# A change to a kernel

A Trainium2 kernel in raw Bass. Each change is traced through the code before it is run; then its result is given, and at the end why.

## The inputs

From the reference program:

~~~python
D_MODEL = 1024
BATCH = 1
SEQ = 512
DEPTH = 2
WINDOWS = (128, 512, 2048)
DILATIONS = (1, 4, 16)
N_GROUPS = 3
HEADS_PER_GROUP = 8
HEAD_DIM = 128
N_ATTN_HEADS = N_GROUPS * HEADS_PER_GROUP
ATTN_OUT_WIDTH = HEADS_PER_GROUP * HEAD_DIM
QKV_WIDTH = N_GROUPS * 3 * HEADS_PER_GROUP * HEAD_DIM
NUM_BUCKETS = 32
MAX_DISTANCE = 2048
LRU_WIDTH = D_MODEL
LRU_BLOCKS = 4
LRU_BLOCK_WIDTH = LRU_WIDTH // LRU_BLOCKS
LRU_CONV_WIDTH = 4
LRU_C = 8.0
D_FF = 3 * D_MODEL
FFN_CONV_WIDTH = 3
RMS_EPS = 1e-6
NEG_INF = -1e30
N_ATTN_LAYERS = (DEPTH + 1) // 2
N_LRU_LAYERS = DEPTH // 2
HEAD_DIM_2 = 64
Q_BLOCK = 128
ROPE_THETA = 10000.0
EPS = 1e-6
NSA_HEADS = 8
NSA_KV_GROUPS = 2
NSA_CMP_LEN = 32
NSA_CMP_STRIDE = 16
NSA_CMP_HIDDEN = 128
NSA_SEL_LEN = 64
NSA_SEL_TOPK = 16
NSA_WINDOW = 512
FORCE_SCORE = 1e9
NSA_WIDTH = NSA_HEADS * HEAD_DIM_2
NSA_KV_WIDTH = NSA_KV_GROUPS * HEAD_DIM_2
FOX_HEADS = 8
FOX_WIDTH = FOX_HEADS * HEAD_DIM_2
MEM_LEN = 256
MEM_HEADS = 4
N_BRANCH = 3
def setup_inputs(seed=0):
    out = dict(first_inputs(seed))
    for name, value in second_inputs(seed + 1).items():
        if name != "x":
            out[name + "_2"] = value
    return out
def setup_inputs(seed=0):
    import zlib
    import numpy as np
    out = dict(_drawn_inputs(seed))
    spreads = {}
    factors = {'lru_ga_b': 8.0,
     'lru_gx_b': 8.0,
     'mem_2': 2.729,
     'norm_g_2': 6.051,
     'mem_norm_g_2': 8.0,
     'nsa_q_norm_2': 8.0,
     'nsa_k_norm_2': 8.0,
     'cmp_pe_k_2': 8.0,
     'cmp_w1_k_2': 3.739,
     'cmp_w2_k_2': 3.663,
     'cmp_pe_v_2': 8.0,
     'fox_q_norm_2': 8.0,
     'fox_k_norm_2': 8.0,
     'mem_q_norm_2': 8.0,
     'mem_k_norm_2': 8.0}
    for name, (base, spread) in spreads.items():
        noise = np.random.default_rng([zlib.crc32(name.encode()), seed]).standard_normal(out[name].shape)
        drawn = base * np.exp(spread * noise) if base else spread * noise
        out[name] = __import__('jax').numpy.asarray(drawn.astype(out[name].dtype))
    for name, factor in factors.items():
        out[name] = (out[name] * factor).astype(out[name].dtype)
    return out
~~~

## The kernel

This version passes the check below. Parts that the changes do not touch are left out, as marked.

~~~python
from contextlib import ExitStack
import numpy as np
import concourse.bass as bass
from concourse import mybir
F32 = mybir.dt.float32
F32R = mybir.dt.float32r
BF16 = mybir.dt.bfloat16
I32 = mybir.dt.int32
ACT = mybir.ActivationFunctionType
ALU = mybir.AluOpType
AX_X = mybir.AxisListType.X
P = 128
T = 512
D = 1024
DC = D // P
TT = T // P
FC = 3 * D // P
NEG = -1.0e30
SLOTS = 3
# ... lines 20 to 24 left out
HD = 64
M = 256
MT = M // P
CMP_L, CMP_S = 32, 16
NC = T // CMP_S - 1
LAYER_COLS = 2 * DC + 9 + 2 * CMP_L + P + HD
C_NORM, C_MEMNORM, C_GAINS, C_PE, C_W2 = 0, DC, 2 * DC, 2 * DC + 9, 2 * DC + 9 + 2 * CMP_L
G_NSA_Q, G_CMP_K, G_SEL_K, G_WIN_K, G_FOX_Q, G_FOX_K, G_MEM_Q, G_MEM_K, G_FOX_BIAS = range(9)
# ... lines 33 to 38 stand in the diff
        self.sem, self.n, self.value, self.counted, self.engine = sem, 0, {}, False, None
    def on(self, instruction, key=None, by=1):
        instruction.then_inc(self.sem, by)
        if not self.counted:
            assert self.engine in (None, instruction.name), "events of one semaphore come from one engine"
            self.engine = instruction.name
        self.n += by
        self.value[key] = self.n
        return self.sem, self.n
    def __getitem__(self, key):
        return self.sem, self.value[key] if self.counted else 1
class Signals:
    def __init__(self, nc, ctx):
        self.every = []
        def new(name):
            self.every.append(Signal(ctx.enter_context(nc.semaphore(name))))
            return self.every[-1]
        self.unit_loaded = [new(f"unit_loaded_{s}") for s in range(SLOTS)]
        self.gains_loaded, self.ident_loaded = new("gains_loaded"), new("ident_loaded")
        self.x_loaded = [new(f"x_loaded_{k}") for k in range(DC // 2)]
        self.lru_loaded, self.taps_loaded = new("lru_cols_loaded"), new("taps_loaded")
        self.bias_loaded = [new(f"bias_loaded_{s}") for s in range(2)]
# ... lines 61 to 67 stand in the diff
        self.weighted, self.rows_turned = new("values_weighted"), new("rows_turned")
        self.rotated, self.compressed = new("rotated"), new("compressed")
        self.hi_done, self.squared = new("hi_done"), new("squared")
        self.wide_ready, self.bank_copied = new("factor_wide_ready"), new("bank_copied")
        self.exponentials, self.turned_out = new("exponentials_done"), new("turned_copied_out")
        self.rows_out, self.act_step = new("rows_copied_out"), new("function_applied")
# ... lines 74 to 76 left out
        self.evicted, self.residual_added = new("bank_evicted"), new("residual_added")
        self.squares_added, self.dve_step = new("squares_added"), new("vector_step_done")
        self.biased, self.maximum, self.normalized = new("logits_biased"), new("maximum_found"), new("rows_normalized")
        self.stored, self.roped = new("output_stored"), new("roped")
        self.prepared, self.gate_rows, self.short_turned_out = new("layer_prepared"), new("gate_rows_ready"), new("short_turned_copied_out")
# ... lines 82 to 92 left out
class Area:
    def __init__(self, nc, at):
        self.nc, self.at = nc, at
    def take(self, name, shape, dt=F32):
        size = 2 if dt == BF16 else 4
        for n in shape[1:]:
            size *= n
        step = 512 if size >= 512 else 32
        self.at = -(-self.at // step) * step
        t = self.nc.alloc_sbuf_tensor_at(name, shape, dt, offset=self.at)
        self.at += -(-size // 32) * 32
        return t
# ... lines 105 to 113 left out
    def __init__(self, name, src, gain, hi, lo, sq, r, n_tiles=TT, banks=(7, 6), heads=False):
        self.name, self.src, self.gain, self.hi, self.lo, self.sq, self.r = name, src, gain, hi, lo, sq, r
# ... lines 116 to 120 left out
class Core:
    def __init__(self, nc, ctx, t):
        self.nc, self.t, self.s = nc, t, Signals(nc, ctx)
        self.bank = [ctx.enter_context(nc.psum_tensor(f"bank{b}", [P, T], F32)) for b in range(8)]
        a = Area(nc, 1152)
        self.w_raw = [a.take(f"w_raw{s}", [P, D]) for s in range(SLOTS)]
        self.w_hi = [a.take(f"w_hi{s}", [P, D], F32R) for s in range(SLOTS)]
        self.w_lo = [a.take(f"w_lo{s}", [P, D], F32R) for s in range(SLOTS)]
# ... lines 129 to 139 left out
        self.hi, self.lo = a.take("in_hi", [P, DC, T], F32R), a.take("in_lo", [P, DC, T], F32R)
        self.y, self.acc = a.take("out_y", [P, DC, T]), a.take("out_squares", [P, T])
        self.sq = [a.take(f"square{j}", [P, T]) for j in range(2)]
# ... lines 143 to 166 left out
    def block_two(self, at):
# ... lines 168 to 177 left out
        self.w1 = flat[:, 0:CMP_L * P]
        self.xw = flat[:, CMP_L * P:CMP_L * (P + 2 * NC)].rearrange("p (l n) -> p l n", l=CMP_L)
# ... lines 180 to 189 stand in the diff
        self.mem_scale, self.mem_minus = a.take("mem_scale", [P, 4 * TT]), a.take("mem_minus", [P, 4 * TT])
        a.at = -(-a.at // 512) * 512
        late = a.at
        self.fb = a.take("fox_base_head", [P, 8, T], BF16)
# ... lines 194 to 200 stand in the diff
        ropes = a.at
# ... lines 202 to 215 stand in the diff
        a = Area(self.nc, 195072)
        self.ml, self.mh, self.mem = a.take("mem_lo", [P, DC, M], F32R), a.take("mem_hi", [P, DC, M], F32R), a.take("mem_in", [P, DC, M])
        a = Area(self.nc, 195072)
        self.z_sq = [a.take(f"z_square{j}", [P, T]) for j in range(DC)]
        a = Area(self.nc, 195072)
        self.fox_v, self.fox_k, self.fox_q = (a.take(n, [P, 4, T]) for n in ("fox_v", "fox_k", "fox_q"))
        a = Area(self.nc, 195072 + 2 * 4 * T * 4)
        fox_hi = a.take("fox_o_hi", [P, 4, T], F32R)
        a = Area(self.nc, -(-inner // 512) * 512)
        nsa_hi, mem_hi = a.take("nsa_o_hi", [P, 4, T], F32R), a.take("mem_o_hi", [P, 4, T], F32R)
        self.o_hi = [nsa_hi, fox_hi, mem_hi]
# ... lines 227 to 234 stand in the diff
        self.uh, self.ul = a.take("u_hi", [P, DC, T], F32R), a.take("u_lo", [P, DC, T], F32R)
        assert a.at <= 195072, a.at
    def gain(self, kind, layer):
# ... lines 238 to 255 left out
    for layer in range(2):
# ... lines 257 to 261 left out
    for layer in range(2):
# ... lines 263 to 268 left out
def pe_unit(pe, c, key, jobs):
    assert c.order[c.u] == key, (c.order[c.u], key)
    hi, lo = c.w_hi[c.u % SLOTS], c.w_lo[c.u % SLOTS]
    pe.wait_ge(*c.s.unit_split[c.u])
    for out, tiles, start, stop in jobs:
        for n, (tile, rh, rl) in enumerate(tiles):
# ... lines 275 to 277 left out
            last = pe.matmul(out, lo[:, w], rh, start=False, stop=stop and n == len(tiles) - 1)
# ... lines 279 to 283 left out
def pe_project(pe, c, key, out, hi, lo, k0=0, start=True, stop=True):
    pe_unit(pe, c, key, [(out, [(k, hi[:, k0 + k, :], lo[:, k0 + k, :]) for k in range(DC)], start, stop)])
def pe_together(pe, c, keys, outs, hi, lo, ready):
    first = c.u
    assert c.order[first:first + len(keys)] == keys
    for k in range(DC):
# ... lines 290 to 292 left out
        for u, out in enumerate(outs):
            if k == 0:
                pe.wait_ge(*c.s.unit_split[first + u])
# ... lines 296 to 298 left out
            last = pe.matmul(out, wl[:, w], hi[:, k, :], start=False, stop=k == DC - 1)
# ... lines 300 to 326 left out
def pe_post_begin(pe, c, name):
# ... lines 328 to 330 left out
    pe.wait_ge(*c.s.factor_found["post", name])
    pe_spread(pe, c, c.bank[6], c.narrow[0], TT, ("post", name))
def act_norm_chunk(act, c, z, k):
    c.s.hi_done.on(act.activation(z.hi[:, k, :], z.src[:, k, :], ACT.Copy, scale=z.gain[:, k:k + 1]), (z.name, k))
    if k >= len(z.sq):
        act.wait_ge(*c.s.tokens_summed[z.name, k - len(z.sq)])
# ... lines 337 to 344 left out
def dve_rsqrt(dve, c, r, ss, tmp, scale, factor=None):
    m, a = tmp
    step = c.s.dve_step
# ... lines 348 to 357 left out
    for turn in range(3):
# ... lines 359 to 363 left out
        last = dve.scalar_tensor_tensor(r, a, 1.5, r, ALU.add, ALU.mult)
        if turn < 2 or factor is not None:
            d = step.on(last)
    if factor is not None:
        dve.wait_ge(*d)
        last = dve.tensor_tensor(r, r, factor[0], ALU.mult)
# ... lines 370 to 382 left out
def dve_post_begin(dve, c, name, gain):
    dve.wait_ge(*c.s.tokens_summed["post", name])
    r, m, a = [b[:, 0:TT] for b in c.narrow]
    c.s.factor_found.on(dve_rsqrt(dve, c, r, c.bank[7][:, 0:TT], (m, a), 1.0 / D), ("post", name))
    dve.wait_ge(*c.s.factor_spread["post", name])
    dve_post_scale(dve, c, name, gain, 0)
def dve_post_scale(dve, c, name, gain, k):
    c.s.dve_step.on(dve.scalar_tensor_tensor(c.sq[k % 2][:, :], c.y[:, k, :], gain[:, k:k + 1], c.bank[6][:, :], ALU.mult, ALU.mult), (name, k))
# ... lines 391 to 400 stand in the diff
        act_norm_chunk(act, c, z, k)
    act_norm_wide(act, c, z)
def dve_norm_start(dve, c, z, post=None, gain=None):
    if post:
# ... lines 405 to 414 left out
def pe_out(pe, c, name, keys, hi, lo, banks, pieces=1, ready=None, begun=0):
# ... lines 416 to 422 left out
def act_out(act, c, name, keys, banks, pieces=1):
    for n in range(DC):
        b = c.bank[banks[n % len(banks)]]
        act.wait_ge(*c.s.unit_multiplied[keys[n * pieces + pieces - 1]])
# ... lines 427 to 460 left out
def pe_values_one(pe, c, a, r):
# ... lines 462 to 464 left out
    if r == 0 and a:
        pe.wait_ge(*c.s.stored["attn", a - 1])
    rows = [c.v[s][0][:, j, :] for j in range(TT)] + [c.v[s][1][:, r, :], c.v[s][2][:, r, :]]
# ... lines 468 to 528 left out
def act_attention_one(act, c, z):
    for h in range(HEADS):
# ... lines 531 to 534 left out
        for j in range(9):
            if h == 0 and j == 0:
                act_norm_start(act, c, z, lambda k: c.s.x_loaded[k // 2]["all"])
            if h == HEADS - 1 and j == 0:
                act.wait_ge(*c.s.prepared["decay"])
# ... lines 540 to 560 left out
def dve_softmax_one(dve, c, a, r):
    w, st, bias = c.logit[r % 2], c.stat[r % 2], c.bias[a % 2]
    dve.wait_ge(*c.s.logits_ready[a, r])
# ... lines 564 to 567 left out
    dve_step = c.s.dve_step
# ... lines 569 to 592 left out
        for j, (kind, g) in enumerate(KINDS):
# ... lines 594 to 627 left out
    c.s.act_step.on(act.activation(e, e, ACT.Exp, scale=-1.0), name)
def dve_log_sigmoid(dve, c, out, v, w, name, key):
    e, z2, p = w
    step = c.s.dve_step
    dve.wait_ge(*c.s.act_step[name])
# ... lines 633 to 659 left out
def dve_decay(dve, c):
# ... lines 661 to 664 left out
    dve.wait_ge(*c.s.dve_step["decay"])
    c.s.prepared.on(dve.tensor_scalar(c.rate[:, :], c.rate[:, :], 8.0, None, ALU.mult), "rate")
def pe_ffn(pe, c, layer, z, post):
    pe_post_begin(pe, c, post)
    pe_norm_start(pe, c, z, [("up", layer, 0, 0), ("up", layer, 0, 1), ("up", layer, 1, 0)])
    for n in range(FC):
        for half in range(2):
            if 2 * n + half < 3:
                continue
            if n >= 3:
                pe.wait_ge(*c.s.evicted["up", layer, n - 3, half])
            pe_project(pe, c, ("up", layer, n, half), c.bank[2 * (n % 3) + half][:, :], z.hi, z.lo)
    def ready(q):
# ... lines 678 to 684 stand in the diff
            w = c.taps[:, 8 * FC * layer + 8 * n + 4 * half:8 * FC * layer + 8 * n + 4 * half + 4]
            act.wait_ge(*c.s.evicted["up", layer, n, half])
# ... lines 687 to 689 left out
        act.wait_ge(*c.s.dve_step["conv", layer, n, 0])
        c.s.act_step.on(act.activation(c.cg[s][:, :], c.cg[s][:, :], ACT.Gelu_apprx_tanh), ("gelu", layer, n))
        act.wait_ge(*c.s.dve_step["gated", layer, n])
# ... lines 693 to 699 left out
def dve_ffn(dve, c, layer, z, post, post_gain):
    dve_norm_start(dve, c, z, post, post_gain)
    d = None
    for n in range(FC):
        s = n % 3 % 2
        for half, buf in ((0, c.cg[s]), (1, c.cv[s])):
            raw = c.raw[half]
            w = c.taps[:, 8 * FC * layer + 8 * n + 4 * half:8 * FC * layer + 8 * n + 4 * half + 4]
            dve.wait_ge(*c.s.unit_multiplied["up", layer, n, half])
            if n:
                dve.wait_ge(*c.s.dve_step["conv", layer, n - 1, half])
            c.s.evicted.on(dve.tensor_tensor(raw[:, :], c.bank[2 * (n % 3) + half][:, :], z.wide, ALU.mult), ("up", layer, n, half))
            dve.wait_ge(*c.s.act_step["conv", layer, n, half])
# ... lines 713 to 715 left out
        dve.wait_ge(*c.s.act_step["gelu", layer, n])
        dve.wait_ge(*c.s.dve_step["conv", layer, n, 1])
# ... lines 718 to 725 left out
def pe_lru(pe, c, z, post):
    pe_post_begin(pe, c, post)
    pe_norm_start(pe, c, z, [("lru_in", n) for n in range(3)])
    for n in range(3, DC):
        pe.wait_ge(*c.s.evicted["lru_in", n - 3])
        pe_project(pe, c, ("lru_in", n), c.bank[n % 3][:, :], z.hi, z.lo)
    for b in range(4):
        banks = [c.bank[4 * ((b + 1) % 2) + q] for q in range(4)]
        pe.wait_ge(*c.s.lo_done["lru", 2 * b + 1, "conv"])
        if b == 1:
            pe.wait_ge(*c.s.evicted["lru_in", DC - 1])
        if b >= 2:
            pe.wait_ge(*c.s.act_step["gate", b - 2])
        pe_unit(pe, c, ("lru_gates", b), [(banks[q][:, :], [(2 * q + k, c.sh[:, 2 * b + k, :], c.sl[:, 2 * b + k, :]) for k in range(2)], True, True)
                                          for q in range(4)])
    pe.wait_ge(*c.s.act_step["gate", 3])
# ... lines 742 to 747 left out
    pe_out(pe, c, "lru_out", [("lru_out", n) for n in range(DC)], c.sh, c.sl, (0, 1, 2, 3), begun=2)
def act_lru_parts(act, c, n):
# ... lines 750 to 756 stand in the diff
        c.s.act_step.on(act.activation(c.xb[:, n, :], c.lru_raw[n % 2][:, :], ACT.Identity, scale=w[:, 3:4], bias=w[:, 4:5]), ("conv", n))
        if n >= 1:
# ... lines 759 to 777 left out
    for ch in range(DC):
        act.wait_ge(*c.s.dve_step["root", ch])
# ... lines 780 to 783 left out
    for ch in range(DC):
        act.wait_ge(*c.s.dve_step["gated", ch])
# ... lines 786 to 793 left out
def dve_lru(dve, c, z, post, post_gain):
    dve_norm_start(dve, c, z, post, post_gain)
    step = c.s.dve_step
    for n in range(DC):
        raw, w = c.lru_raw[n % 2], c.lru[:, 8 * n:8 * n + 8]
        dve.wait_ge(*c.s.unit_multiplied["lru_in", n])
        if n >= 2:
            dve.wait_ge(*step["conv", n - 2, 3])
        c.s.evicted.on(dve.tensor_tensor(raw[:, :], c.bank[n % 3][:, :], z.wide, ALU.mult), ("lru_in", n))
        if n >= 1:
            dve_lru_parts(dve, c, n - 1)
        dve.wait_ge(*c.s.act_step["conv", n])
# ... lines 806 to 811 left out
    for ch in range(DC):
        dve.wait_ge(*c.s.act_step["gate_x", ch])
        step.on(dve.tensor_tensor(c.gx[:, ch, :], c.gx[:, ch, :], c.xb[:, ch, :], ALU.mult), ("gated_x", ch))
    for ch in range(DC):
        dve.wait_ge(*c.s.act_step["decay", ch])
# ... lines 817 to 823 left out
    for ch in range(DC):
        if ch < DC // 2:
            dve_lru_gb(dve, c, z, ch)
        dve.wait_ge(*c.s.act_step["sqrt", ch])
# ... lines 828 to 832 left out
    for ch in range(DC):
        dve.wait_ge(*c.s.act_step["gelu", ch])
# ... lines 835 to 840 left out
    def __init__(self, m, kind, dst, gain=None, heads=2, memory=False):
        self.m, self.kind, self.dst, self.gain, self.heads, self.memory = m, kind, dst, gain, heads, memory
        self.n = M if memory else T
        self.tiles = self.n // P
        self.turn, self.group, self.at = 0, None, None
class Group:
    def __init__(self, c, which, every, col):
        self.of = [every[m] for m in which]
        self.heads, self.tiles, self.memory = self.of[0].heads, self.of[0].tiles, self.of[0].memory
        self.w, self.last, self.col = self.heads * self.tiles, which[-1], col
        self.cols = self.w * len(which)
        self.r = c.group_r[col // 64][:, 0:self.cols]
        for i, s in enumerate(self.of):
# ... lines 854 to 860 stand in the diff
        for m in (2 * n, 2 * n + 1):
# ... lines 862 to 882 left out
    if s and s.kind in ("q", "k"):
# ... lines 884 to 900 left out
def pe_projections(pe, c, layer):
    z, zm = c.layer_norm(layer), c.memory_norm(layer)
    every, groups = slots(c)
    compressed, memory = pe_compressed(pe, c, layer), pe_memory(pe, c, zm)
    c.free = {b: None for b in range(8)}
    pe_norm_start(pe, c, z, [("z", layer, m) for m in range(3)])
    for m in range(SLOTS_TWO + 1):
        if m < SLOTS_TWO:
            s = every[m]
            if m >= 3:
# ... lines 911 to 914 left out
                hi, lo = (zm.hi, zm.lo) if s.memory else (z.hi, z.lo)
# ... lines 916 to 923 left out
def pe_later(pe, c, layer, what, s):
    if what == "sums":
        pe.wait_ge(*c.s.squared["ep", layer, s.m])
# ... lines 927 to 934 left out
    elif what == "spread":
        pe.wait_ge(*(c.s.widened[layer, s.m] if s.heads == 2 else c.s.factor_found["ep", layer, s.group.last]))
# ... lines 937 to 942 left out
    elif what == "rope":
        pe.wait_ge(*(c.s.stored["ep", layer, s.m] if s.kind == "k" else c.s.bank_copied["z", layer, s.m] if s.kind == "q" else c.s.evicted["z", layer, s.m]))
# ... lines 945 to 954 left out
    elif what == "gates":
        pe.wait_ge(*c.s.act_step["gates", layer])
# ... lines 957 to 961 left out
def act_projections(act, c, layer):
    z, zm = c.layer_norm(layer), c.memory_norm(layer)
    every, groups = slots(c)
# ... lines 965 to 971 stand in the diff
    for m in range(SLOTS_TWO + 1):
# ... lines 973 to 987 left out
def act_widen(act, c, layer, s):
    act.wait_ge(*c.s.factor_found["ep", layer, s.group.last])
    if s.m >= 25:
        act.wait_ge(*c.s.factor_spread["ep", layer, s.m - 2])
    r = s.group.r[:, s.at:s.at + s.group.w]
    c.s.widened.on(act.activation(c.ep_wide[s.m % 2][:, :].rearrange("p (h d) -> p h d", d=HD), r.unsqueeze(2).to_broadcast([P, 2 * s.tiles, HD]), ACT.Copy), (layer, s.m))
def act_epilogue(act, c, layer, s, every):
    bank = c.bank[s.m % 4]
    if s.kind in ("q", "k"):
        act.wait_ge(*c.s.unit_multiplied["z", layer, s.m])
        gain = c.cols[:, layer, C_GAINS + s.gain:C_GAINS + s.gain + 1]
        c.s.bank_copied.on(act.activation(s.dst, bank[:, 0:s.n], ACT.Copy, scale=gain), ("z", layer, s.m))
        if s.turn >= 2:
            act.wait_ge(*c.s.tokens_summed["ep", layer, two_turns_back(every, s).m])
# ... lines 1002 to 1007 left out
def dve_projections(dve, c, layer):
    z, zm = c.layer_norm(layer), c.memory_norm(layer)
    every, groups = slots(c)
    compressed, memory, forget = dve_compressed(dve, c, layer), dve_memory(dve, c, layer, zm), dve_forget(dve, c, layer)
# ... lines 1012 to 1041 left out
def dve_epilogue(dve, c, layer, s, every, z):
    bank = c.bank[s.m % 4]
    if s.kind in ("q", "k"):
        return
    dve.wait_ge(*c.s.unit_multiplied["z", layer, s.m])
    if s.kind == "rows":
        if s.turn >= 2:
            dve.wait_ge(*c.s.rows_turned[layer, two_turns_back(every, s).m])
        last = dve.tensor_tensor(c.ep_vt[s.turn % 2][:, 0:s.n], bank[:, 0:s.n], z.wide, ALU.mult)
    elif s.kind == "gates":
        dve.tensor_tensor(c.gs[0:32, :], bank[0:32, :], z.wide[0:32, :], ALU.mult)
        last = dve.tensor_tensor(c.fr[F_ROW:P, :], bank[F_ROW:P, :], z.wide[F_ROW:P, :], ALU.mult)
    else:
        last = dve.tensor_tensor(s.dst, bank[:, :], z.wide, ALU.mult)
    c.s.evicted.on(last, ("z", layer, s.m))
def dve_later(dve, c, layer, what, s, z):
    if what == "factors":
        dve_group_factors(dve, c, layer, s, z)
    elif what == "spread":
        dve.wait_ge(*c.s.factor_spread["ep", layer, s.m])
        dve.wait_ge(*c.s.bank_copied["z", layer, s.m])
        c.s.stored.on(dve.tensor_tensor(s.dst, s.dst, c.bank[6][:, 0:s.n], ALU.mult), ("ep", layer, s.m))
    elif what == "rope":
        dve.wait_ge(*c.s.rotated[layer, s.m])
        if s.m:
            dve.wait_ge(*c.s.roped[layer, 0 if s.m == 3 else s.m - 1])
# ... lines 1068 to 1074 stand in the diff
def dve_group_factors(dve, c, layer, g, z):
    step, count = c.s.dve_step, len(g.of)
    dve.wait_ge(*c.s.tokens_summed["ep", layer, g.last])
    dve.wait_ge(*c.s.prepared[z.name])
# ... lines 1079 to 1097 left out
    d = c.s.factor_found.on(dve.tensor_tensor(split(r), split(r), f, ALU.mult), ("ep", layer, g.last))
# ... lines 1099 to 1120 left out
    _, layer = z.name
# ... lines 1122 to 1143 left out
def pe_compress(pe, c, layer, which):
    yield
    b = c.bank[5]
    pe.wait_ge(*c.s.prepared["xw", layer, which])
# ... lines 1148 to 1153 left out
def pe_compressed(pe, c, layer):
    cb, w2 = c.bank[5], c.cols[:, layer, C_W2:C_W2 + P + HD]
    yield from pe_compress(pe, c, layer, 0)
    pe.wait_ge(*c.s.act_step["cmp", layer, 0])
# ... lines 1158 to 1160 left out
    pe.wait_ge(*c.s.squared["cmp", layer])
# ... lines 1162 to 1165 left out
    pe.wait_ge(*c.s.prepared["cmp_wide", layer])
# ... lines 1167 to 1170 left out
    pe.wait_ge(*c.s.act_step["cmp", layer, 1])
# ... lines 1172 to 1175 left out
def act_compress(act, c, layer, which):
    yield
    act.wait_ge(*c.s.compressed[layer, which])
    if which:
        act.wait_ge(*c.s.compressed[layer, "keys"])
    c.s.act_step.on(act.activation(c.hid[:, :], c.bank[5][:, 0:2 * NC], ACT.Silu), ("cmp", layer, which))
    yield
def act_compressed(act, c, layer):
    cb = c.bank[5]
    yield from act_compress(act, c, layer, 0)
    act.wait_ge(*c.s.compressed[layer, 0])
    c.s.w1_loaded.on(act.dma_start(c.w1, c.t["cmp_w1"][2 * layer + 1]), (layer, 1), 16)
# ... lines 1188 to 1194 stand in the diff
    yield
    yield from act_compress(act, c, layer, 1)
    act.wait_ge(*c.s.compressed[layer, "values"])
    c.s.bank_copied.on(act.activation(c.cmp_v[:, :], cb[0:NC, 0:P], ACT.Copy), ("cmp", layer))
def dve_compress(dve, c, layer, which):
# ... lines 1200 to 1203 left out
    else:
        dve.wait_ge(*c.s.roped[layer, 0])
        dve.wait_ge(*c.s.dve_step["blank", layer])
    for g in range(2):
        rows = slice(g * HD, (g + 1) * HD)
# ... lines 1209 to 1215 left out
def dve_compressed(dve, c, layer):
    yield from dve_compress(dve, c, layer, 0)
    yield
    dve.wait_ge(*c.s.tokens_summed["cmp", layer])
# ... lines 1220 to 1222 left out
    c.s.prepared.on(dve.tensor_copy(c.cmp_wide[:, :].rearrange("p (h d) -> p h d", d=HD), nar[0].unsqueeze(2).to_broadcast([NC, 2, HD])), ("cmp_wide", layer))
    yield
# ... lines 1225 to 1231 stand in the diff
    lo, hi, top = slice(F_ROW, P), slice(F_ROW + 32, P), slice(F_ROW, F_ROW + 32)
    raw, rest, acc = c.fr, w[1], w[2]
# ... lines 1234 to 1266 left out
        d = step.on(dve.tensor_scalar(c.fb[:, h, :], c.fox_base[:, :], k[:, K_SEL + h:K_SEL + h + 1], None, ALU.mult), ("fox_base", layer, h))
        yield
# ... lines 1269 to 1275 stand in the diff
        self.index = self.t = None
def tasks_of(layer):
# ... lines 1278 to 1283 left out
            for pair in zip(tile(n, a), tile(n, b)):
                out += pair
# ... lines 1286 to 1293 stand in the diff
TAIL_MERGE = {144: (0, 1), 145: (1, 2), 146: (2, 0), 147: (3, 3), 148: (4, 4)}
STEPS = TASKS + 12
# ... lines 1296 to 1304 left out
def pe_attend(pe, c, layer):
    z, tasks = c.layer_norm(layer), tasks_of(layer)
    pe.wait_ge(*c.s.roped[layer, 8])
    pe.wait_ge(*c.s.stored["cmp", layer])
    for now in range(STEPS):
        if now < TASKS:
            pe_logits(pe, c, tasks[now])
        if 0 <= now - 2 < TASKS:
            pe_turn(pe, c, tasks[now - 2])
        if 0 <= now - 4 < TASKS:
            pe_output(pe, c, tasks[now - 4])
# ... lines 1316 to 1322 stand in the diff
            j, b = TAIL_MERGE[now]
# ... lines 1324 to 1340 stand in the diff
    pe.wait_ge(*c.s.stored["rows", layer, n, j])
    pe_free(pe, c, b)
    for i in range(TT):
        m = pe.matmul(c.bank[b][:, i * P:i * P + P], c.o_rows[n % 2][j][:, i, :], c.ident[:, :], is_transpose=True)
# ... lines 1345 to 1367 stand in the diff
    u = 3 + t.index % 2
    b, p = c.bank[u], c.at_p[t.index % 3]
# ... lines 1370 to 1375 left out
def pe_output(pe, c, t):
    u = 5 + t.index % 2
    o, pt, values = c.bank[u][:, 0:t.width], c.at_pt[t.index % 3], values_of(c, t)
    if t.index == 0:
        pe.wait_ge(*c.s.bank_copied["cmp", t.layer])
# ... lines 1381 to 1388 left out
def act_attend(act, c, layer):
    tasks = tasks_of(layer)
    for now in range(STEPS):
# ... lines 1392 to 1397 left out
        if now < TASKS:
# ... lines 1399 to 1401 left out
            if t.index >= 3:
                act.wait_ge(*c.s.turned[t.t - 3])
# ... lines 1404 to 1415 stand in the diff
        s = c.o_all[:, n + 4 * j, :]
        c.s.act_step.on(act.activation(s, s, ACT.Silu), ("silu", layer, n, j))
# ... lines 1418 to 1427 left out
def dve_attend(dve, c, layer):
# ... lines 1429 to 1434 stand in the diff
        if now < TASKS:
            t = tasks[now]
            st = c.at_st[t.index % 6]
            dve.wait_ge(*c.s.logits_ready[t.t])
            if t.t >= 6:
                dve.wait_ge(*c.s.stored[t.t - 6])
# ... lines 1441 to 1470 left out
def dve_back(dve, c, layer, n, j, b):
    o = c.o_all[:, n + 4 * j, :]
    dve.wait_ge(*c.s.rows_turned["back", layer, n, j])
    dve.wait_ge(*c.s.act_step["silu", layer, n, j])
# ... lines 1475 to 1478 left out
def dve_store(dve, c, t):
    st, o = c.at_st[t.index % 6], c.bank[5 + t.index % 2][:, 0:t.width]
    kind = {"fox": 1, "mem": 2}.get(t.kind, 0)
# ... lines 1482 to 1484 left out
    dve.wait_ge(*c.s.dve_step["factor", t.t])
    if t.n >= 2 and t.kind in ("cmp", "fox", "mem"):
        dve.wait_ge(*c.s.rows_turned["back", t.layer, t.n - 2, kind])
    if t.kind in ("sel", "win"):
        dve.wait_ge(*c.s.stored[t.t - 2])
# ... lines 1490 to 1499 left out
def pe_merge(pe, c, layer):
# ... lines 1501 to 1521 left out
    for n in range(2, DC):
        b = W_OUT_BANKS[n % 4]
        if n >= 4:
            pe.wait_ge(*c.s.residual_added["w_out", layer, n - 4])
# ... lines 1526 to 1528 left out
def act_merge(act, c, layer):
    for i in range(4):
# ... lines 1531 to 1533 left out
        for e in range(2):
            act.wait_ge(*c.s.dve_step["sum", layer, i, e])
            c.s.hi_done.on(act.activation(c.uh[:, 2 * i + e, :], c.g[3 * e][:, :], ACT.Copy), ("merge", layer, i, e))
    if layer == 0:
# ... lines 1538 to 1540 left out
        for k in range(DC):
            act.wait_ge(*c.s.residual_added["w_out", 0, k])
            act_norm_chunk(act, c, z, k)
    else:
        for k in range(1, DC, 2):
            act.wait_ge(*c.s.residual_added["w_out", 1, k])
            c.s.out_stored.on(act.dma_start(c.t["out"][:, (k - 1) * T:(k + 1) * T], c.x[:, k - 1:k + 1, :].rearrange("p a b -> p (a b)")), k, 16)
        act.wait_ge(*c.s.out_stored[DC - 1])
def dve_merge(dve, c, layer):
    z, g, step = c.layer_norm(layer), [b[:, :] for b in c.g], c.s.dve_step
    for i in range(4):
        for j in range(6):
            dve.wait_ge(*c.s.unit_multiplied["merge", layer, i, j])
            if i:
                dve.wait_ge(*(c.s.lo_done["merge", layer, i - 1, j // 3] if j % 3 == 0 else step["add", layer, i - 1, j]))
            c.s.evicted.on(dve.tensor_tensor(g[j], c.bank[j][:, :], z.wide, ALU.mult), ("merge", layer, i, j))
        for br in range(3):
            for e in range(2):
                j = 3 * e + br
                dve.wait_ge(*c.s.unit_multiplied["branch", layer, i, br])
                dve.wait_ge(*c.s.act_step["merge", layer, i, j])
# ... lines 1562 to 1564 left out
                    d = step.on(dve.tensor_tensor(g[3 * e], g[3 * e], g[j], ALU.add), ("add", layer, i, j))
# ... lines 1566 to 1577 left out
def pe_program(pe, c):
# ... lines 1579 to 1587 left out
    pe.wait_ge(*c.s.prepared["masks"])
    for layer in range(2):
# ... lines 1590 to 1608 left out
    for layer in range(2):
# ... lines 1610 to 1612 left out
def dve_program(dve, c):
# ... lines 1614 to 1621 left out
    dve_ffn(dve, c, 1, norms["ffn1"], "lru_out", c.gain(1, 1))
    for layer in range(2):
        dve_projections(dve, c, layer)
# ... lines 1625 to 1630 stand in the diff
        if u >= SLOTS:
            pool.wait_ge(*c.s.unit_multiplied[u - SLOTS])
        d = c.s.unit_hi.on(pool.tensor_scalar(c.w_hi[s][:, :], c.w_raw[s][:, :], 1.0, 0.0, ALU.mult, ALU.add))
        pool.wait_ge(*d)
        for quarter in range(4):
# ... lines 1636 to 1641 stand in the diff
        if u >= SLOTS:
            sp.wait_ge(*c.s.unit_split[u - SLOTS])
# ... lines 1644 to 1647 left out
        c.order = unit_order()
# ... lines 1649 to 1660 left out
def _bias_rows(rel_bias):
    u = np.arange(P)
    out = np.empty((HEADS, P, DIL * T + 2 * P), np.float32)
    def put(lo, m, valid, dil, g):
        rows = rel_bias[_bucket(np.clip(m, 0, P) * dil)]
# ... lines 1666 to 1682 left out
def _layout_one(i):
    f = {k: np.asarray(v) for k, v in i.items()}
    qkv = _units(f["attn_w_qkv"][0]).reshape(GROUPS, 3, HEADS, P, D)
    order = [(2, 0), (2, 1), (2, 2), (0, 0), (1, 0), (0, 1), (1, 1), (0, 2), (1, 2)]
    parts = [qkv[g, kind, h][None] for h in range(HEADS) for kind, g in order]
    parts.append(_units(f["attn_w_o"][0]))
    def ffn(layer):
        up = _units(f["ffn_w_up"][layer])
# ... lines 1691 to 1701 left out
    for layer in range(2):
# ... lines 1703 to 1712 left out
def _layout_two(i):
# ... lines 1714 to 1717 left out
    for layer in range(2):
        w = f["w_in"][layer]
        kv = _units(w[:, 512:1280])
        fr = np.concatenate([w[:, 3352:3360]] * 3 + [zero], axis=1)
# ... lines 1722 to 1764 left out
    sel = np.stack([inside & (p % 8 == h) for h in range(8)], axis=1)
# ... lines 1766 to 1786 left out
~~~

## The check

Each version is built for the chip and then run in the instruction-level simulator with its race detector on. The run must end, and the outputs must be finite and agree with the reference within bounds. A version can fail by a data race, a semaphore race, a deadlock, NaN or inf, wrong values, a read of memory that it has not written, or a refusal by the build. The simulator fills memory that was never written with NaN and refuses most reads of bytes that still belong to an earlier tile.

## Change 1, to the kernel above

~~~diff
--- before.py
+++ after.py
@@ -33,6 +33,7 @@
 K_COS, K_SIN, K_ROT, K_MASK, K_CMASK, K_HALF, K_SEL, K_PART = 0, T, 2 * T, 2 * T + P, 2 * T + 2 * P, 2 * T + 3 * P, 2 * T + 3 * P + 2, 2 * T + 3 * P + 10
 CONST_COLS = K_PART + 3
 F_ROW = 64
+FREE = 195072 - 2048
 N_COLS = 8 * 8
 class Signal:
     def __init__(self, sem):
@@ -61,7 +62,7 @@
         self.consts_loaded = new("consts_loaded")
         self.w1_loaded, self.mem_loaded = new("cmp_w1_loaded"), new("mem_loaded")
         self.out_stored = new("out_stored")
-        self.unit_hi, self.unit_split = new("unit_hi_done"), new("unit_split")
+        self.unit_hi, self.unit_split, self.post_added = new("unit_hi_done"), new("unit_split"), new("post_added")
         self.unit_multiplied = new("unit_multiplied")
         self.tokens_summed, self.factor_spread = new("tokens_summed"), new("factor_spread")
         self.logits_ready, self.turned = new("logits_ready"), new("turned")
@@ -180,10 +181,12 @@
         inner = a.at
         self.nsa_q, self.mem_q = a.take("nsa_q", [P, 4, T]), a.take("mem_q", [P, 4, T])
         merged = a.at
-        self.sel_k, self.win_k = a.take("sel_k", [P, T]), a.take("win_k", [P, T])
+        self.sel_k, self.win_k = ([a.take(f"{n}{j}", [P, T]) for j in range(2)] for n in ("sel_k", "win_k"))
         self.sel_v, self.win_v = a.take("sel_v", [P, TT, P]), a.take("win_v", [P, TT, P])
         self.mem_k, self.mem_v = a.take("mem_k", [P, 4, M]), a.take("mem_v", [P, MT, T])
-        self.cmp_k, self.cmp_v = a.take("cmp_k", [P, NC]), a.take("cmp_v", [NC, P])
+        self.cmp_k = [a.take(f"cmp_k{j}", [P, NC]) for j in range(2)]
+        self.at_st = [a.take(f"at_st{j}", [P, 6]) for j in range(6)]
+        self.cmp_v = a.take("cmp_v", [NC, P])
         self.gate = a.take("gate_rows", [P, TT, 32])
         self.fox_base, self.fox_rhs = a.take("fox_base", [P, T], BF16), a.take("fox_rhs", [P, T], BF16)
         self.nsa_scale, self.nsa_minus = a.take("nsa_scale", [P, 8 * TT]), a.take("nsa_minus", [P, 8 * TT])
@@ -194,7 +197,8 @@
         work = a.at
         a = Area(self.nc, late)
         self.kc = [a.take(n, [P, T]) for n in ("cmp_src_k", "cmp_src_v")]
-        self.gs, self.fr = a.take("gate_cols", [P, T]), a.take("forget", [P, T])
+        self.gs = self.fr = a.take("gate_cols_and_forget", [P, T])
+        self.fw = [a.take("forget_work0", [P, T])]
         assert a.at == work
         self.ep_sq = [a.take(f"ep_sq{j}", [P, T]) for j in range(2)]
         self.ep_vt = [a.take(f"ep_vt{j}", [P, T]) for j in range(2)]
@@ -202,14 +206,14 @@
         self.ep_rope = [a.take(f"ep_rope{j}", [P, T]) for j in range(2)]
         self.group_r = [a.take(f"group_r{j}", [P, 64]) for j in range(5)]
         self.group_m, self.group_a = a.take("group_m", [P, 64]), a.take("group_a", [P, 64])
-        self.fw = [a.take(f"forget_work{j}", [P, T]) for j in range(3)]
+        self.fw += [a.take(f"forget_work{j}", [P, T]) for j in (1, 2)]
         a.at = -(-a.at // 512) * 512
         self.ep_wide = [Area(self.nc, a.at).take("ep_wide0", [P, T]), Area(self.nc, ropes).take("ep_wide1", [P, T])]
         self.mem_sq = [a.take(f"mem_square{j}", [P, M]) for j in range(2)]
         self.mem_r = Factor(a, "mem_factor", MT, heads=True)
         self.hid = a.take("cmp_hidden", [P, 2 * NC])
         self.parts = [a.take(f"fox_part{j}", [P, T], BF16) for j in range(3)]
-        self.cmp_sq = a.take("cmp_squares", [P, NC])
+        self.cmp_raw, self.cmp_sq = a.take("cmp_raw", [P, NC]), a.take("cmp_squares", [P, NC])
         self.cmp_nar = [a.take(f"cmp_nar{j}", [NC, 2]) for j in range(3)]
         self.cmp_wide = a.take("cmp_wide", [NC, P])
         assert a.at <= 195072, a.at
@@ -227,8 +231,9 @@
         a = Area(self.nc, work)
         self.at_p = [a.take(f"at_p{j}", [P, T]) for j in range(3)]
         self.at_pt = [a.take(f"at_pt{j}", [P, T]) for j in range(3)]
-        self.at_st = [a.take(f"at_st{j}", [P, 6]) for j in range(6)]
         self.o_rows = [[a.take(f"o_rows{s}{j}", [P, TT, P]) for j in range(3)] for s in range(2)]
+        assert a.at <= FREE, a.at
+        self.fq = [Area(self.nc, at - 2048).take("fox_q_first", [P, T]), a.take("fox_q_second", [P, T])]
         assert a.at <= 195072, a.at
         a = Area(self.nc, merged)
         self.g = [a.take(f"merge_g{j}", [P, T]) for j in range(6)]
@@ -391,10 +396,12 @@
 def dve_post_chunk(dve, c, name, gain, k):
     if k + 1 < DC:
         if k >= 1:
-            dve.wait_ge(*c.s.residual_added[name, k - 1])
+            dve.wait_ge(*c.s.post_added[name, k - 1])
         dve_post_scale(dve, c, name, gain, k + 1)
-    dve.wait_ge(*c.s.dve_step[name, k])
-    c.s.residual_added.on(dve.tensor_tensor(c.x[:, k, :], c.x[:, k, :], c.sq[k % 2][:, :], ALU.add), (name, k))
+def pool_post(pool, c, name):
+    for k in range(DC):
+        pool.wait_ge(*c.s.dve_step[name, k])
+        c.s.post_added.on(pool.tensor_tensor(c.x[:, k, :], c.x[:, k, :], c.sq[k % 2][:, :], ALU.add), (name, k))
 def act_norm_start(act, c, z, came):
     for k in range(DC):
         act.wait_ge(*came(k))
@@ -678,7 +685,7 @@
         return c.s.lo_done["hid", layer, FC - 1 if q == 2 else FC - 7] if q in (0, 2) else None
     pe_out(pe, c, ("down", layer), [("down", layer, n, q) for n in range(DC) for q in range(3)], c.hid_hi, c.hid_lo, (6, 7), 3, ready)
 def act_ffn(act, c, layer, z, post):
-    act_norm_start(act, c, z, lambda k: c.s.residual_added[post, k])
+    act_norm_start(act, c, z, lambda k: c.s.post_added[post, k])
     for n in range(FC):
         s = n % 3 % 2
         for half, buf in ((0, c.cg[s]), (1, c.cv[s])):
@@ -750,7 +757,7 @@
     act.wait_ge(*c.s.dve_step["conv", n, 3])
     c.s.hi_done.on(act.activation(c.sh[:, n, :], c.xb[:, n, :], ACT.Copy), ("lru", n, "conv"))
 def act_lru(act, c, z, post):
-    act_norm_start(act, c, z, lambda k: c.s.residual_added[post, k])
+    act_norm_start(act, c, z, lambda k: c.s.post_added[post, k])
     for n in range(DC):
         w = c.lru[:, 8 * n:8 * n + 8]
         act.wait_ge(*c.s.evicted["lru_in", n])
@@ -854,7 +861,7 @@
             s.group, s.at = self, i * self.w
 def slots(c):
     out = [("key", c.kc[0][:, :]), ("value", c.kc[1][:, :]), ("gates", None)]
-    out += [("k", c.sel_k[:, :], G_SEL_K), ("k", c.win_k[:, :], G_WIN_K)]
+    out += [("k", c.sel_k[0][:, :], G_SEL_K), ("k", c.win_k[0][:, :], G_WIN_K)]
     out += [("q", c.nsa_q[:, n, :], G_NSA_Q) for n in range(4)]
     out += [("rows", c.sel_v[:, :, :]), ("rows", c.win_v[:, :, :])]
     for n in range(4):
@@ -965,7 +972,7 @@
     compressed, memory = act_compressed(act, c, layer), act_memory(act, c, zm)
     if layer == 0:
         for k in range(DC):
-            act.wait_ge(*c.s.residual_added[("down", 1), k])
+            act.wait_ge(*c.s.post_added[("down", 1), k])
             act_norm_chunk(act, c, z, k)
         c.s.w1_loaded.on(act.dma_start(c.w1, c.t["cmp_w1"][0]), (0, 0), 16)
     act_norm_wide(act, c, z)
@@ -1068,7 +1075,14 @@
         c.s.dve_step.on(dve.tensor_tensor(c.ep_rope[0][:, :], s.dst, c.kk[:, K_COS:K_COS + T], ALU.mult))
         d = c.s.dve_step.on(dve.tensor_tensor(c.ep_rope[1][:, :], c.bank[5][:, :], c.kk[:, K_SIN:K_SIN + T], ALU.mult), ("rot", layer, s.m))
         dve.wait_ge(*d)
-        c.s.roped.on(dve.tensor_tensor(s.dst, c.ep_rope[0][:, :], c.ep_rope[1][:, :], ALU.add), (layer, s.m))
+        if s.kind == "k":
+            first, second = (c.sel_k, c.win_k)[s.m - 3]
+            dve.memset(second[0:HD, :], 0.0)
+            dve.memset(first[HD:P, :], 0.0)
+            dve.tensor_tensor(second[HD:P, :], c.ep_rope[0][HD:P, :], c.ep_rope[1][HD:P, :], ALU.add)
+            c.s.roped.on(dve.tensor_tensor(first[0:HD, :], c.ep_rope[0][0:HD, :], c.ep_rope[1][0:HD, :], ALU.add), (layer, s.m))
+        else:
+            c.s.roped.on(dve.tensor_tensor(s.dst, c.ep_rope[0][:, :], c.ep_rope[1][:, :], ALU.add), (layer, s.m))
     elif what == "gates":
         dve.wait_ge(*c.s.rows_turned[layer, s.m])
         c.s.gate_rows.on(dve.tensor_copy(c.gate[:, :, :], c.bank[4][:, 0:TT * 32].rearrange("p (t n) -> p t n", n=32)), layer)
@@ -1188,7 +1202,7 @@
     act.wait_ge(*c.s.compressed[layer, "keys"])
     for g in range(2):
         rows = slice(g * HD, (g + 1) * HD)
-        act.activation(c.cmp_k[rows, :], cb[rows, g * NC:(g + 1) * NC], ACT.Copy)
+        act.activation(c.cmp_raw[rows, :], cb[rows, g * NC:(g + 1) * NC], ACT.Copy)
         m = act.activation(c.cmp_sq[rows, :], cb[rows, g * NC:(g + 1) * NC], ACT.Square)
     c.s.squared.on(m, ("cmp", layer))
     yield
@@ -1225,7 +1239,11 @@
     dve.wait_ge(*c.s.factor_spread["cmp", layer])
     dve.wait_ge(*c.s.squared["cmp", layer])
     gain = c.cols[:, layer, C_GAINS + G_CMP_K:C_GAINS + G_CMP_K + 1]
-    c.s.stored.on(dve.scalar_tensor_tensor(c.cmp_k[:, :], c.cmp_k[:, :], gain, c.bank[6][:, 0:NC], ALU.mult, ALU.mult), ("cmp", layer))
+    for g in range(2):
+        rows = slice(g * HD, (g + 1) * HD)
+        dve.memset(c.cmp_k[1 - g][rows, :], 0.0)
+        d = dve.scalar_tensor_tensor(c.cmp_k[g][rows, :], c.cmp_raw[rows, :], gain[rows, :], c.bank[6][rows, 0:NC], ALU.mult, ALU.mult)
+    c.s.stored.on(d, ("cmp", layer))
     yield from dve_compress(dve, c, layer, 1)
 def dve_forget(dve, c, layer):
     k, w, parts, step = c.kk, c.fw, c.parts, c.s.dve_step
@@ -1269,7 +1287,7 @@
 class Task:
     def __init__(self, layer, n, i, j, kind):
         self.layer, self.n, self.i, self.j, self.kind = layer, n, i, j, kind
-        self.q, self.h = slice(i * P, i * P + P), slice(j * HD, (j + 1) * HD)
+        self.q = slice(i * P, i * P + P)
         self.keys, self.width = {"cmp": NC, "mem": M}.get(kind, (i + 1) * P), P if kind == "mem" else HD
         self.which = {"cmp": 0, "sel": 1, "win": 2}.get(kind)
         self.rows, self.tiles = min(self.keys, P), (self.keys + P - 1) // P
@@ -1286,8 +1304,8 @@
     for index, t in enumerate(out):
         t.index, t.t = index, layer * len(out) + index
     return out
-CHUNK, TASKS = 36, 144
-GATE_STEPS = {s: (0, s - 10) for s in range(10, 18)} | {s: (1, s - 19) for s in range(19, 27)} | {s: (2, s - 28) for s in range(28, 36)}
+CHUNK, TASKS, STAGE = 36, 144, 5
+GATE_STEPS = {10: (0, 0), 14: (0, 4), 19: (1, 0), 23: (1, 4), 28: (2, 0), 32: (2, 4)}
 GATE_OUT = {18: (0, 0), 27: (0, 1), 0: (1, 2)}
 BACK = {5: 0, 7: 1, 9: 2}
 BACK_HI, BACK_LO = {6: 0, 8: 1, 10: 2}, {7: 0, 9: 1, 11: 2}
@@ -1316,7 +1334,7 @@
         n, step = divmod(now, CHUNK)
         if n < 4 and step in GATE_STEPS:
             u, k = GATE_STEPS[step]
-            pe_silu_tile(pe, c, layer, z, 3 * n + u, k)
+            pe_silu_half(pe, c, layer, z, 3 * n + u, k)
         if n and step in BACK:
             pe_back(pe, c, layer, n - 1, BACK[step], 6 if now == TASKS + 7 else 7)
         if now in TAIL_MERGE:
@@ -1324,17 +1342,19 @@
             pe_merge_unit(pe, c, layer, z, 0, j)
         if now == TASKS + 7:
             pe_merge_unit(pe, c, layer, z, 0, 5)
-def pe_silu_tile(pe, c, layer, z, u, k):
+def pe_silu_half(pe, c, layer, z, u, first):
     key = ("silu", layer, u)
     assert c.order[c.u] == key
-    if k == 0:
+    if first == 0:
         pe.wait_ge(*c.s.unit_split[c.u])
         pe_free(pe, c, 7)
-    hi, lo, w, out = c.w_hi[c.u % SLOTS], c.w_lo[c.u % SLOTS], slice(k * P, k * P + P), c.bank[7][:, :]
-    pe.matmul(out, hi[:, w], z.hi[:, k, :], start=k == 0, stop=False)
-    pe.matmul(out, hi[:, w], z.lo[:, k, :], start=False, stop=False)
-    last = pe.matmul(out, lo[:, w], z.hi[:, k, :], start=False, stop=k == DC - 1)
-    if k == DC - 1:
+    hi, lo, out = c.w_hi[c.u % SLOTS], c.w_lo[c.u % SLOTS], c.bank[7][:, :]
+    for k in range(first, first + DC // 2):
+        w = slice(k * P, k * P + P)
+        pe.matmul(out, hi[:, w], z.hi[:, k, :], start=k == 0, stop=False)
+        pe.matmul(out, hi[:, w], z.lo[:, k, :], start=False, stop=False)
+        last = pe.matmul(out, lo[:, w], z.hi[:, k, :], start=False, stop=k == DC - 1)
+    if first:
         pe_unit_done(c, key, last)
         c.free[7] = c.s.evicted["silu", layer, u]
 def pe_back(pe, c, layer, n, j, b):
@@ -1345,23 +1365,24 @@
     c.s.rows_turned.on(m, ("back", layer, n, j))
     c.free[b] = c.s.gated["back", layer, n, j]
 def pe_logits(pe, c, t):
-    b, q, i, j, h, last = c.bank[t.index % 3], t.q, t.i, t.j, t.h, slice(t.i * P, (t.i + 1) * P)
+    b, q, i, j, last = c.bank[t.index % 3], t.q, t.i, t.j, slice(t.i * P, (t.i + 1) * P)
     pe_free(pe, c, t.index % 3)
     c.free[t.index % 3] = c.s.exponentials[t.t]
     if t.kind == "cmp":
-        pe.matmul(b[:, 0:NC], c.nsa_q[h, t.n, q], c.cmp_k[h, :], start=True, stop=False)
+        pe.matmul(b[:, 0:NC], c.nsa_q[:, t.n, q], c.cmp_k[j][:, :], start=True, stop=False)
         m = pe.matmul(b[:, 0:NC], c.identb[:, :], c.maskb[:, P + 32 * i:P + 32 * i + NC], start=False, stop=True)
     elif t.kind == "mem":
         m = pe.matmul(b[:, 0:M], c.mem_q[:, t.n, q], c.mem_k[:, t.n, :], start=True, stop=True)
     elif t.kind == "fox":
         pe.wait_ge(*c.s.stored["ep", t.layer, 24 + 2 * t.n])
         pe.wait_ge(*c.s.dve_step["fox_base", t.layer, 2 * t.n + j])
-        pe.matmul(b[:, 0:t.keys], c.fox_q[h, t.n, q], c.fox_k[h, t.n, 0:t.keys], start=True, stop=False)
+        pe.wait_ge(*c.s.act_step["staged", t.layer, t.n])
+        pe.matmul(b[:, 0:t.keys], c.fq[j][:, q], c.fox_k[:, t.n, 0:t.keys], start=True, stop=False)
         pe.matmul(b[:, 0:t.keys], c.fb[:, 2 * t.n + j, q], c.fox_rhs[:, 0:t.keys], start=False, stop=False)
         m = pe.matmul(b[:, last], c.identb[:, :], c.maskb[:, 0:P], start=False, stop=True)
     else:
-        k = c.sel_k if t.kind == "sel" else c.win_k
-        pe.matmul(b[:, 0:t.keys], c.nsa_q[h, t.n, q], k[h, 0:t.keys], start=True, stop=False)
+        k = (c.sel_k if t.kind == "sel" else c.win_k)[j]
+        pe.matmul(b[:, 0:t.keys], c.nsa_q[:, t.n, q], k[:, 0:t.keys], start=True, stop=False)
         m = pe.matmul(b[:, last], c.identb[:, :], c.maskb[:, 0:P], start=False, stop=True)
     c.s.logits_ready.on(m, t.t)
 def pe_turn(pe, c, t):
@@ -1404,12 +1425,24 @@
             c.s.exponentials.on(act.activation(c.at_p[t.index % 3][:, 0:t.keys], c.bank[t.index % 3][:, 0:t.keys], ACT.Exp,
                                                scale=exp_scale(c, t), bias=st[:, 1:2], accum_out=st[:, 2:3]), t.t)
         n, step = divmod(now, CHUNK)
+        if n < 4 and step == STAGE:
+            act_stage(act, c, layer, n, tasks)
         if n and step == 3:
             act_silu(act, c, layer, n - 1)
         if n and step in BACK_HI:
             j = BACK_HI[step]
             act.wait_ge(*c.s.gated["back", layer, n - 1, j])
             c.s.hi_done.on(act.activation(c.o_hi[j][:, n - 1, :], c.o_all[:, n - 1 + 4 * j, :], ACT.Copy), ("back", layer, n - 1, j))
+def act_stage(act, c, layer, n, tasks):
+    if n:
+        act.wait_ge(*c.s.logits_ready[tasks[CHUNK * n - 3].t])
+    else:
+        act.wait_ge(*c.s.prepared["fox_blank", layer])
+    act.wait_ge(*c.s.stored["ep", layer, 23 + 2 * n])
+    for j in range(2):
+        h = slice(j * HD, (j + 1) * HD)
+        d = act.activation(c.fq[j][h, :], c.fox_q[h, n, :], ACT.Copy)
+    c.s.act_step.on(d, ("staged", layer, n))
 def act_silu(act, c, layer, n):
     for j in range(3):
         act.wait_ge(*c.s.evicted["silu", layer, 3 * n + j])
@@ -1429,6 +1462,8 @@
     z, step, tasks = c.layer_norm(layer), c.s.dve_step, tasks_of(layer)
     dve.wait_ge(*step["nsa_scale", layer])
     dve.wait_ge(*step["mem_scale", layer])
+    dve.memset(c.fq[0][HD:P, :], 0.0)
+    c.s.prepared.on(dve.memset(c.fq[1][0:HD, :], 0.0), ("fox_blank", layer))
     for now in range(STEPS):
         if 0 <= now - 5 < TASKS:
             dve_store(dve, c, tasks[now - 5])
@@ -1625,6 +1660,8 @@
         dve_attend(dve, c, layer)
         dve_merge(dve, c, layer)
 def pool_program(pool, c):
+    begins = {("up", 0, 0, 0): "attn_out", ("lru_in", 0): ("down", 0), ("up", 1, 0, 0): "lru_out", ("z", 0, 0): ("down", 1)}
+    post = {c.order.index(key) + SLOTS - 1: name for key, name in begins.items()}
     for u in range(len(c.order)):
         s = u % SLOTS
         pool.wait_ge(*c.s.unit_loaded[s][u])
@@ -1636,6 +1673,8 @@
             w = slice(quarter * D // 4, (quarter + 1) * D // 4)
             last = pool.tensor_tensor(c.w_lo[s][:, w], c.w_raw[s][:, w], c.w_hi[s][:, w].bitcast(F32), ALU.subtract)
         c.s.unit_split.on(last, u)
+        if u in post:
+            pool_post(pool, c, post[u])
 def sp_program(sp, c):
     for u in range(len(c.order)):
         s = u % SLOTS
~~~

### Trace

1. The hunks in order.
- `FREE` = 193024; new semaphore `post_added`.
- `sel_k`, `win_k` and `cmp_k` become pairs; `at_st` moves out of the attention work area.
- `gs` and `fr` share one buffer, `fw[0]` takes the old `fr` place; `cmp_raw` is new.
- `fq[0]` sits at `at - 2048`, `fq[1]` after `o_rows`.
- The residual add of the post norm moves to `pool_post`; three ACT norm loops wait on `post_added`.
- The rope of the two key slots writes two half-zero tiles; the compressed key does likewise.
- Silu tiles go in two halves of four, bank 7; `t.h` is gone.
- Logits contract over 128 rows; `act_stage` copies `fox_q` into `fq`; DVE blanks `fq`.

2. Space. Relative to `work`, `at_p` and `at_pt` take 12288 and `o_rows` 12288, so `fq[1]` is at work+24576 to work+26624. The `FREE` assert leaves exactly those 2048 bytes. The projection area loses 2048 (`fw[0]`) and gains 128 (`cmp_raw`). Ahead of `work` come 4096 for keys, 128 for `cmp_k`, and 192 for `at_st`, plus rounding. The value of `at` is in lines left out, so no total can be formed. This stays a residual build risk.

3. Shared `gs`/`fr`. `dve_epilogue` writes `c.gs[0:32, :]` and `c.fr[F_ROW:P, :]` with F_ROW = 64: disjoint rows. `fb` is 1024 bytes per head, so heads 4 and 5 cover this buffer and heads 6 and 7 cover `fw[0]`. Does a `fox_base` write hit live data? It follows the whole forget computation on the same DVE stream, and `gs` already lay under heads 4 and 5. `fw[0]` under 6 and 7 is log-sigmoid work, whose result precedes `fox_base`. The offsets still add to four tiles for `assert a.at == work`.

4. `pool_post` for hang. For "attn_out" it runs after the split of unit index("up",0,0,0)+2. That split needs `unit_multiplied` of index-1, the last output unit, which PE reaches without the new norm. DVE's first two scales need only PE's statistics; the later ones also wait on `post_added` of the chunk two back. The first three "up" units are split before the post, and index+3 would have to wait for PE's use of index anyway. PE then needs the norm, ACT needs `post_added[post, k]`, Pool needs `dve_step[name, k]`: no edge returns to a later Pool unit. The same count holds for "lru_in", layer-1 "up" and "z".

5. `pool_post` for races. Trip k=0: DVE scales chunk 0 into `sq[0]`, then chunk 1 into `sq[1]`. Trip k=1 waits `post_added[name, 0]` before chunk 2 enters `sq[0]`. Trip k=6 waits for 5 before chunk 7 enters `sq[1]`; k=7 scales nothing. Does a reader of x miss the Pool write? ACT waits on `post_added` at all three sites; the DVE low part needs `hi_done`, which follows that wait. Lines 405 to 414 are left out, so this rests on the use of the high part. Both Pool inputs and the output are SBUF fp32, legal for GpSimd. Each Pool core reads only its own partitions here, so the cross-core warning in the Trainium skill's "GPSIMD Engine Reference" does not apply. `post_added` has only Pool increments, and Pool adds are waited on by a count.

6. Key rope, m=3. `first` = `sel_k[0]` = `s.dst`. DVE waits `rotated`, and waits d after both products. PE and DVE have then finished reading `s.dst`, so `dve.memset(first[HD:P, :], 0.0)` is safe. `second[HD:P]` takes rows 64 to 127 of both products, `first[0:HD]` the rest. m=4 selects `win_k`; m=0 has kind "key" and m=5 to 8 kind "q", so they take the else. Only the last op increments `roped`. Is an earlier unsignalled op covered? The Trainium skill's PSUM page calls the VectorE queue strict FIFO, and the Tensor page likewise; the DRAIN keeps a next op from starting until the pipe empties. The later increment covers the earlier writes. Inputs start in the same quadrant, 64 or 0.

7. Compressed key. ACT writes `cmp_raw` rows 0:64, squares, then rows 64:128, squares, and `squared` is on the last. DVE waits `squared` and `factor_spread` before reading. For g=0 it blanks `cmp_k[1][0:64]` and fills `cmp_k[0][0:64]`; g=1 blanks `cmp_k[0][64:128]` and fills `cmp_k[1][64:128]`. All 62 columns across the two tiles are set on every row. One PSUM tensor input, one SBUF: legal.

8. Logits. The old product was rows h of q with rows h of k. For NSA the new product adds zero k rows times finite q rows; `roped[layer, 8]` covers all q tiles. For fox, `fq[j]` is zero outside h while `fox_k[:, n]` is full after the wait on 24+2n. Values agree, with no NaN from unwritten rows.

9. Staging. `act_stage` n=0 waits `fox_blank`, issued after all of `dve_projections`, so `fox_q` is stored in full whichever of 23+2n and 24+2n is the query. The writes to `fq[j][h]` touch rows disjoint from the memsets. At n=1, now=41, ACT has already done the exponential of task 41, hence PE has done the logits of tasks 0 to 41, including every fox task of chunk 0. n=3 runs at now=113 likewise. The overwrite of `fq` is therefore safe even beyond the printed wait on index 36n-3. `o_hi[1][:, n-1]` overwrites `fox_q` later in the same ACT stream.

10. Could staging hang? Only if a fox task had local index 5 or less, since ACT passes those exponentials first. `tasks_of` is mostly left out; the wait on 36n-3 puts fox near the end of a chunk, but does not show its start. This is not closed by a printed line.

11. `fq` bytes. `fq[1]` covers the tail of the projection area (near `cmp_wide` and neighbours). PE's read of `cmp_wide` ends before `factor_spread["cmp"]`, which DVE has waited on, so the memset follows. `fq[0]` lies below `at`; its former owner is in left-out lines. `at_st` moves to bytes that only `g` reuses after attention, if at all.

12. Silu halves. Steps 10 and 14 cover k=0..3 and 4..7; `start` is true at k=0 only, `stop` at k=7. `if first:` fires at 4, once per unit, so `c.u` advances once. No other unit uses bank 7 between, as back turns are at 5, 7 and 9. Evictions at 18, 27 and 36 still follow 14, 23 and 32, and the next `pe_free(7)` at 19 and 28 comes after them.

13. Weighing. No printed line gives a fault. The open points are the owner of `at - 2048`, the byte total and the first fox index. The riskiest new access is the rewrite of `fq` by ACT while PE may read it, closed by the exponential of task 36n+5 preceding the stage. The forecast is a pass, with an overlap race at `fq[0]` as the next likeliest result.

Verdict before the run: it passes the check (chance of passing: 77 in 100).

### Result

The version passed the check. It also gave the right result on a Trainium2 chip.

## Why change 1 passed

A near version read memory that it had not written, or went out of bounds:

~~~text
RuntimeError: Attempt to read data for sbuf tensor mem_factor_square1_199 (id: 156) accessed memory that's potentially conflicting with
  - ep_wide0_194 (line 103, 
~~~

From that version to this one:

~~~diff
--- before.py
+++ after.py
@@ -199,5 +199,5 @@
         self.kc = [a.take(n, [P, T]) for n in ("cmp_src_k", "cmp_src_v")]
         self.gs = self.fr = a.take("gate_cols_and_forget", [P, T])
-        self.mem_sq = [a.take(f"mem_square{j}", [P, M]) for j in range(2)]
+        self.fw = [a.take("forget_work0", [P, T])]
         assert a.at == work
         self.ep_sq = [a.take(f"ep_sq{j}", [P, T]) for j in range(2)]
@@ -207,7 +207,8 @@
         self.group_r = [a.take(f"group_r{j}", [P, 64]) for j in range(5)]
         self.group_m, self.group_a = a.take("group_m", [P, 64]), a.take("group_a", [P, 64])
-        self.fw = [a.take(f"forget_work{j}", [P, T]) for j in range(3)]
+        self.fw += [a.take(f"forget_work{j}", [P, T]) for j in (1, 2)]
         a.at = -(-a.at // 512) * 512
         self.ep_wide = [Area(self.nc, a.at).take("ep_wide0", [P, T]), Area(self.nc, ropes).take("ep_wide1", [P, T])]
+        self.mem_sq = [a.take(f"mem_square{j}", [P, M]) for j in range(2)]
         self.mem_r = Factor(a, "mem_factor", MT, heads=True)
         self.hid = a.take("cmp_hidden", [P, 2 * NC])
~~~

The easiest place to break is the byte range of `ep_wide0`. It is made by `Area(self.nc, a.at).take("ep_wide0", [P, T])`, a separate `Area`, so `a.at` does not advance and the next `a.take` starts on the same 2048 bytes. What comes next decides the case.

In the passing version it is `self.mem_sq = [a.take(f"mem_square{j}", [P, M]) for j in range(2)]`: two tiles of 256 × 4 = 1024 bytes, exactly 2048. `mem_factor` therefore begins where `ep_wide0` ends, and of the tiles taken in this area only the memory squares share its bytes.

The near version had moved `mem_sq` up under `late`, as the fourth 2048-byte piece before `assert a.at == work`. Nothing then filled the space, and `Factor(a, "mem_factor", ...)` began inside `ep_wide0`. The message names that pair: a read of `mem_factor_square1` conflicting with `ep_wide0`. The rule comes from the message and the check: most reads of bytes that still belong to another tensor are refused. The overlap follows from the code.

Putting `forget_work0` under `late` keeps the assert true and leaves `mem_sq` as the filler. That the squares are finished before `ep_wide0` is written is likely; those lines are left out, and the run bears it out. The same code also gave the right result on a Trainium2 chip.

The trace in hindsight. The forecast was right, but no step examined `ep_wide0` against `mem_sq` or `mem_factor`, the overlap on which the near version fell. Step 2 mentioned the move of `fw[0]` only as a byte count.

Step 11 is false: "bytes that only `g` reuses". From `merged`, `g` covers 6 × 2048 = 12288 bytes, while `at_st` starts at 20736 (8192 + 4096 + 8192 + 256), inside `u_hi` (12288 to 28672).

Step 6 leans on a wrong reason: the Trainium skill's page "VectorE: DVE Perf Modes" says that a next op that is not held starts earlier, and that the DRAIN is not a data-visibility fence. What supports the single increment is the in-order VectorE queue, and the run raised no race there.

Steps 2, 3, 5, 9, 10 and 11 rested partly on left-out lines. The result settles the space total, the owner of `at - 2048` and the fear of a hang from an early fox task.

To carry over. When buffers move in a hand-laid area, find each tile taken through a separate `Area` that leaves `a.at` in place, and add up which tiles now fall on its bytes and when they are last read.
